# A change to a kernel

A Trainium2 kernel in raw Bass. Each change is traced through the code before it is run; then its result is given, and at the end why.

## The inputs

From the reference program:

~~~python
D_MODEL = 1024
BATCH = 1
SEQ = 128
DEPTH = 2
DEC_BATCH = 1
DEC_SEQ = 128
PAST_LEN = 128
F32 = jnp.float32
GRID_W = 64
HEAD_DIM = 64
HEADS_PER_GROUP = D_MODEL // (4 * HEAD_DIM)
MIX_WIDTH = 4 * HEADS_PER_GROUP * HEAD_DIM
WIN_HEADS = HEADS_PER_GROUP
WIN_KV_HEADS = WIN_HEADS // 2
WINDOW = 128
BLOCK = 128
DIFF_HEADS = HEADS_PER_GROUP
DIFF_HALF = HEAD_DIM // 2
MLA_HEADS = HEADS_PER_GROUP
MLA_Q_RANK = 3 * D_MODEL // 16
MLA_KV_RANK = D_MODEL // 8
MLA_NOPE = HEAD_DIM
MLA_ROPE = HEAD_DIM // 2
MLA_VDIM = HEAD_DIM
NA_HEADS = HEADS_PER_GROUP
NA_ROWS = 8
NA_COLS = 16
D_FF = ((8 * D_MODEL // 3 + 127) // 128) * 128
N_EXPERTS = 8
TOP_K = 2
D_FF_EXPERT = 7 * D_MODEL // 2
ROPE_THETA = 10000.0
EPS = 1e-6
NEG_INF = -1e30
DENSE_KEY_LIMIT = 2048
Q_BLOCK = 128
IN_WIDTH = sum(IN_SIZES)
kernel_name = 'hybrid_diffusion_parallel_heads_step'
~~~

The reference program's inputs, by name, type and shape:

~~~text
x_prompt: float32 [1, 128, 1024]
x_sample: float32 [1, 128, 1024]
cache_win_k: float32 [1, 2, 2, 128, 64]
cache_win_v: float32 [1, 2, 2, 128, 64]
cache_diff_k: float32 [1, 2, 4, 128, 64]
cache_diff_v: float32 [1, 2, 4, 128, 64]
cache_mla_ckv: float32 [1, 2, 128, 128]
cache_mla_kpe: float32 [1, 2, 128, 32]
cache_na_k: float32 [1, 2, 4, 128, 64]
cache_na_v: float32 [1, 2, 4, 128, 64]
c: float32 [1, 1024]
c_ctx: float32 [1024]
w_ada: float32 [2, 1024, 6144]
b_ada: float32 [2, 6144]
norm_mix_pre: float32 [2, 1024]
norm_mix_post: float32 [2, 1024]
norm_ffn_pre: float32 [2, 1024]
norm_ffn_post: float32 [2, 1024]
w_in: float32 [2, 1024, 2400]
w_o: float32 [2, 1024, 1024]
win_sink: float32 [2, 4]
diff_lq1: float32 [2, 32]
diff_lk1: float32 [2, 32]
diff_lq2: float32 [2, 32]
diff_lk2: float32 [2, 32]
diff_subln: float32 [2, 64]
mla_q_norm: float32 [2, 192]
mla_kv_norm: float32 [2, 128]
mla_wuq: float32 [2, 192, 384]
mla_wukv: float32 [2, 128, 512]
na_rpb: float32 [2, 4, 15, 31]
ffn_w_gate: float32 [1, 1024, 2816]
ffn_w_up: float32 [1, 1024, 2816]
ffn_w_down: float32 [1, 2816, 1024]
moe_router: float32 [1, 1024, 8]
moe_w_gate: float32 [1, 8, 1024, 3584]
moe_w_up: float32 [1, 8, 1024, 3584]
moe_w_down: float32 [1, 8, 3584, 1024]
~~~

## The kernel

This version passes the check below. Parts that the changes do not touch are left out, as marked.

~~~python
import math
from contextlib import ExitStack
import numpy as np
import concourse.bass as bass
from concourse import mybir
F32 = mybir.dt.float32
F32R = mybir.dt.float32r
I32 = mybir.dt.int32
ALU = mybir.AluOpType
ACT = mybir.ActivationFunctionType
AX = mybir.AxisListType.X
P = 128
# ... lines 13 to 22 left out
NE = 8
# ... lines 24 to 32 left out
CAP = P
# ... lines 34 to 147 left out
def y0_count(l, which, j=0):
    return 3 if which else 3 * l + j + 1
def y1_end(l, which, j=0):
    return FFN_U + 3 * NFF if which else wo_u(l, j) + 2
def sq_count(l, which, s, j=0):
    return 6 * l + 4 * which + (s if which else 2 * j + s) + 1
def bcast_row(src, l, n, parts=P):
    return bass.AP(tensor=src.tensor, offset=l * n, ap=[[0, parts], [1, n]])
def program(nc, ins, outs):
# ... lines 157 to 160 left out
    with ExitStack() as ctx:
# ... lines 162 to 170 left out
        region = sb("region", [P, REGION])
# ... lines 172 to 236 left out
        rt = region[:, 8960:9152].rearrange("p (a b) -> p a b", a=12)
# ... lines 238 to 267 left out
        m_done = sem("moe_done")
# ... lines 269 to 276 left out
        psq, prs, x_upd = (sem(n) for n in ("post_sq", "post_rstd", "x_updated"))
        g_T, g_evac, g_out = (sem(n) for n in ("gate_T", "gate_T_evac", "gate_stored"))
        g_in = [sem("gate_rows0"), sem("gate_rows1")]
# ... lines 280 to 283 left out
        m_y0, m_y1, m_c, m_acc = (sem(n) for n in ("moe_y_half0", "moe_y_half1", "moe_comb", "moe_acc"))
# ... lines 285 to 287 left out
        pool_step, act_step, dve_step = sem("pool_step"), sem("act_step"), sem("dve_step")
# ... lines 289 to 375 left out
        def _(sp):
# ... lines 377 to 468 left out
            with sp.If(n > CAP):
# ... lines 470 to 477 left out
        def _(pool):
            steps = [0]
            def link(i):
                steps[0] += 1
                i.then_inc(pool_step, 1)
                pool.wait_ge(pool_step, steps[0])
# ... lines 484 to 499 left out
            def post_half(l, s):
                o = 24 + 3 * (4 * l + s)
                pool.wait_ge(psq, sq_count(l, 0, s, 0))
                link(pool.tensor_scalar(stat[:, 120 + o // 3:121 + o // 3], stat[:, o:o + 1], D * EPS, None, ALU.add))
            def post_rstd(l, which, s):
                q = 4 * l + 2 * which + s
                o = 24 + 3 * q
                pool.wait_ge(psq, sq_count(l, which, s, 1))
# ... lines 508 to 640 left out
        def _(act):
# ... lines 642 to 653 left out
            steps = [0]
            def link(i):
                steps[0] += 1
                i.then_inc(act_step, 1)
                act.wait_ge(act_step, steps[0])
# ... lines 659 to 728 left out
            def post_half(l, s, j):
                q = 4 * l + s
                n = sq_count(l, 0, s, j)
                y_done(l, 0, s, j)
                if n > 1:
                    act.wait_ge(psq, n - 1)
                act.activation(junk[:, 0:512], ps[:, 2 + 2 * s + j, :], ACT.Square,
                               accum_out=stat[:, 24 + 3 * q + j:25 + 3 * q + j]).then_inc(psq, 1)
            def post_sq(l, which, s):
                q = 4 * l + 2 * which + s
                act.wait_ge(psq, sq_count(l, 1, s) - 1)
                if q < 6:
                    y_done(l, 1, s)
                    src, dst = ps[:, 2 + 2 * s:4 + 2 * s, :], junk.rearrange("p (a b) -> p a b", a=2)
                else:
                    src, dst = acc[s], junk
                act.activation(dst, src, ACT.Square, accum_out=stat[:, 24 + 3 * q:25 + 3 * q]).then_inc(psq, 1)
# ... lines 746 to 775 left out
            def route():
# ... lines 777 to 783 left out
                act.activation(rt[:, 11, 8:10], rt[:, 11, 6:8], ACT.Exp).then_inc(r_exp, 1)
                act.activation(rt[:, 9, 0:1], rt[:, 11, 6:7], ACT.Copy).then_inc(m_sil, 1)
# ... lines 786 to 865 left out
            for l in range(DEPTH):
# ... lines 867 to 883 left out
                else:
                    for s in range(2):
                        post_sq(0, 1, s)
# ... lines 887 to 891 left out
                    norm_hi(1, 0, 0)
                    norm_scale(1, 0, 1)
                    norm_h(1, 0, 1)
                    norm_hi(1, 0, 1)
                    rows(1, 2)
                    act.wait_ge(out_ctx[0], NOUT)
                def c_sq(s):
                    act.wait_ge(win_evac[s], NWIN * l + NWIN - 1)
                    o, r = 192 * s, 48 + 6 * (2 * l + s)
                    act.activation(xn[:, 0, o:o + QR], proj[s][:, CQ:CQ + QR], ACT.Square, accum_out=stat[:, r:r + 1])
                    act.activation(otmp[:, 128 * s:128 * s + P], proj[s][:, CKV:CKV + P], ACT.Square,
                                   accum_out=stat[:, r + 1:r + 2]).then_inc(csq, 1)
                for j in range(NWIN):
                    split_to(min(win_u(l, j) + 3, win_u(l, NWIN)) if l else (6, 7, 8, 9, 10)[j])
                    if j == NWIN - 1:
                        c_sq(1)
                    act.wait_ge(win_mm0, NWIN * l + j + 1)
                    for dst, src in proj_copies(0, j):
                        last = act.activation(dst, src, ACT.Copy)
                    last.then_inc(win_evac[0], 1)
                    if j == NWIN - 2:
                        c_sq(0)
                        act.activation(kp4[0].rearrange("p (h d) -> p h d", h=4),
                                       proj[0][:, KPE:KPE + 32].unsqueeze(1).to_broadcast([P, 4, 32]), ACT.Copy).then_inc(kp4_ready[0], 1)
                    split_to(min(win_u(l, j) + 4, win_u(l, NWIN)) if l else (6, 7, 8, 10, 10)[j])
                split_to(wo_u(l, 0) + 1)
                for s, step in FIRST_BY[0]:
                    prep(l, s, step)
                exps(l, 0)
                act.wait_ge(lam_s, l + 1)
                act.activation(lam[:, 2:4], lam[:, 0:2], ACT.Exp).then_inc(lam_e, 1)
                rows(l, 2 + l)
                exps(l, 1)
                for i in range(10):
                    if i % 2:
                        probs_T_keys1(l, i)
                    if i < 8 and (i % 2, LATER[i // 2]) in LATER_BY[0]:
                        prep(l, i % 2, LATER[i // 2])
                    if i + 2 < 10:
                        exps(l, i + 2)
                    if l == 0 and i == 3:
                        rows(0, 3)
                    if i == 7:
                        split_to(wo_u(l, 0) + 3)
                gate_cols(l, 0, 6)
                if l == 0:
                    rows(0, 4)
                for s in range(2):
                    act.wait_ge(oT, 2 * l + s + 1)
                    act.activation(x_hi[:, s, :].rearrange("p (a b) -> p a b", a=2), o_T(s), ACT.Copy).then_inc(o_hi, 1)
                    if l and s == 0:
                        rows(1, 4)
                post_half(l, 0, 0)
                split_to(wo_u(l, 0) + 4)
                post_half(l, 1, 0)
                act.wait_ge(out_ctx[l], NOUT)
                if l == 0:
                    split_to(wo_u(l, 2) + 2)
                post_half(l, 0, 1)
                norm_sq(l, 1, 0)
                if l:
                    post_half(l, 1, 1)
                norm_scale(l, 1, 0)
                if l == 0:
                    post_half(l, 1, 1)
                if l:
                    norm_sq(l, 1, 1)
                norm_h(l, 1, 0)
                if l == 0:
                    norm_hi(l, 1, 0)
                    norm_sq(l, 1, 1)
                norm_scale(l, 1, 1)
                rows(l, 5)
                norm_h(l, 1, 1)
                if l == 0:
                    norm_hi(l, 1, 1)
                    rows(1, 1)
                    split_to(FFN_U + 3)
                    ffn()
            route()
# ... lines 972 to 982 stand in the diff
            def link(i):
                steps[0] += 1
                i.then_inc(dve_step, 1)
                dve.wait_ge(dve_step, steps[0])
            def lo(t, c):
                dve.wait_ge(hi_done, 6 * t + (c + 1))
                if prev_in_slot(c) is not None:
                    dve.wait_ge(used, 6 * t + prev_in_slot(c) + 1)
                n = slice(0, width(c))
                dve.tensor_sub(split_lo(c, n), raw[:, raw_of(c) % NRAW, n], split_hi(c, n)).then_inc(lo_done, 1)
            def split_to(end):
                for u in range(split[0], end):
                    lo(0, u)
                split[0] = max(split[0], end)
            def b2(v, n):
                return v.unsqueeze(2).to_broadcast([P, v.shape[1], n])
            link(dve.memset(cond[:, :, :, :], 0.0))
            dve.wait_ge(cond_T, 1)
            for i in range(2):
                last = dve.tensor_copy(cond[:, :, i, 2 * i:2 * i + 2], ps[:, 6, 0:16].rearrange("p (s k) -> p k s", s=2))
            last.then_inc(cond_ready, 1)
            def init_columns():
                dve.wait_ge(init_T, 1)
                dve.tensor_scalar(gcol[:, :, :, :], ps[:, 2, 0:64].rearrange("p (a l k) -> p a l k", a=4, l=DEPTH), math.sqrt(D), None, ALU.mult)
                dve.tensor_copy(bcol[:, :, :, :], ps[:, 2, 128:224].rearrange("p (l a k) -> p l a k", l=DEPTH, a=6)).then_inc(init_cols, 1)
                dve.wait_ge(init_cols, 1)
            sections = [0]
            def section(l, k):
                sections[0] += 1
                assert SECTIONS[sections[0] - 1] == (l, k)
                dve.wait_ge(col_T, sections[0])
                src = col_ps(l, k).rearrange("p (t i s) -> p i t s", i=2, s=2)
                def col(v):
                    return v.rearrange("p (i t) -> p i t", i=2).unsqueeze(3).to_broadcast([P, 2, 4, 2])
                def two(v):
                    return v.rearrange("p (i t) s -> p i t s", i=2)
                if l == 0 and k < 2:
                    n = slice(4 - 4 * k, 8 - 4 * k)
                    dve.tensor_tensor(mod[:, 0, 0, n, :], src[:, 1], b2(bcol[:, 0, 0, n], 2), ALU.add)
                    link(dve.tensor_tensor(mtmp[:, n, :], src[:, 0], b2(bcol[:, 0, 1, n], 2), ALU.add))
                    dve.scalar_tensor_tensor(out=mod[:, 0, 1, n, :], in0=mtmp[:, n, :], scalar=1.0, in1=b2(gcol[:, 0, 0, n], 2),
                                             op0=ALU.add, op1=ALU.mult).then_inc(mod_ready, 1)
                elif k % 3 == 0:
                    dve.tensor_tensor(two(mod[:, l, k, :, :]), src, col(bcol[:, l, k, :]), ALU.add).then_inc(mod_ready, 1)
                else:
                    link(dve.tensor_tensor(two(mtmp[:, :, :]), src, col(bcol[:, l, k, :]), ALU.add))
                    g = gcol[:, {1: 0, 2: 1, 4: 2, 5: 3}[k], l, :]
                    dve.scalar_tensor_tensor(out=mod[:, l, k, :, :], in0=mtmp[:, :, :], scalar=1.0 if k % 3 == 1 else 0.0,
                                             in1=b2(g, 2), op0=ALU.add, op1=ALU.mult).then_inc(mod_ready, 1)
                dve.wait_ge(mod_ready, sections[0])
            def norm_h(l, which, s):
                q = 4 * l + 2 * which + s
                h = h_of(l, which)[s]
                dve.wait_ge(nT, 2 * q + 1)
                for k in range(4):
                    last = dve.tensor_scalar(h[:, P * k:P * k + P], ps[:, T_bank(l, which, s), P * k:P * k + P],
                                             mod[:, l, 3 * which + 1, k, s:s + 1], mod[:, l, 3 * which, k, s:s + 1],
                                             ALU.mult, ALU.add)
                last.then_inc(nh[0], 1)
            def norm_lo(l, which, s, halves=(0, 1)):
                q = 4 * l + 2 * which + s
                for h in halves:
                    n = slice(512 * h, 512 * h + 512)
                    dve.wait_ge(nhi, half_count(q, h))
                    dve.tensor_sub(x_lo[:, s, n], h_of(l, which)[s][:, n], x_hi[:, s, n]).then_inc(nlo, 1)
            def rope(v, g, w):
                cc, sc = (C_COS64, C_SIN64) if w == 64 else (C_COS32, C_SIN32)
                n = g * w
                t1, t2 = xn[:, 1, 0:n], xn[:, 1, 512:512 + n]
                cos = cst[:, cc:cc + w].unsqueeze(1).to_broadcast([P, g, w])
                sin = cst[:, sc:sc + w].rearrange("p (a b m) -> p a b m", a=2, b=2)
                v4 = v.rearrange("p (g a b m) -> p g a b m", g=g, a=2, b=2)
                t4 = t2.rearrange("p (g a b m) -> p g a b m", g=g, a=2, b=2)
                for a in range(2):
                    for h in range(2):
                        dve.tensor_tensor(t4[:, :, a, h, :], v4[:, :, a, 1 - h, :],
                                          sin[:, a, h, :].unsqueeze(1).to_broadcast([P, g, w // 4]), ALU.mult)
                link(dve.tensor_tensor(t1.rearrange("p (g w) -> p g w", g=g), v.rearrange("p (g w) -> p g w", g=g), cos, ALU.mult))
                return dve.tensor_tensor(v, t1, t2, ALU.add)
            def prep(l, step):
# ... lines 1063 to 1081 left out
                t4 = t2.rearrange("p (g a b m) -> p g a b m", g=4, a=2, b=2)
                for a in range(2):
                    for h in range(2):
                        dve.tensor_tensor(t4[:, :, a, h, :], v4[:, :, a, 1 - h, :],
                                          sin[:, a, h, :].unsqueeze(1).to_broadcast([P, 4, 8]), ALU.mult)
                link(dve.tensor_tensor(t1.rearrange("p (g w) -> p g w", g=4), v.rearrange("p (g w) -> p g w", g=4),
                                       cst[:, C_COS32:C_COS32 + 32].unsqueeze(1).to_broadcast([P, 4, 32]), ALU.mult))
                return dve.tensor_tensor(v, t1, t2, ALU.add)
            def soft_pre(l, i):
                it, s = ITEMS[i // 2], i % 2
                sc = SCALE[it]
                v = score_view(s)
                dve.wait_ge(scores, 10 * l + i + 1)
                mx, nb = sm[:, s, 0:4], sm[:, s, 4:8]
                if it == "D" and s == 1:
                    pv = probs(i)
                    for a in range(2):
                        dve.scalar_tensor_tensor(out=pv[:, 2 * a:2 * a + 2, 0:P], in0=v[:, 2 * a:2 * a + 2, 0:P], scalar=sc,
                                                 in1=bm.rearrange("p (b a k) -> p a b k", b=2, a=2)[:, a], op0=ALU.mult, op1=ALU.add)
                    link(dve.tensor_scalar(pv[:, :, P:2 * P], v[:, :, P:2 * P], sc, None, ALU.mult))
                    link(dve.tensor_reduce(mx, pv, AX, ALU.max))
                    dve.tensor_scalar(nb, mx, -1.0, None, ALU.mult).then_inc(sm_bias, 1)
                    return
                link(dve.tensor_reduce(mx, v, AX, ALU.max))
                if it != "A":
                    dve.tensor_scalar(nb, mx, -sc, None, ALU.mult).then_inc(sm_bias, 1)
                    return
                sink = par[:, R_SINK:R_SINK + 4]
                link(dve.scalar_tensor_tensor(out=sm[:, s, 24:28], in0=mx, scalar=sc, in1=sink, op0=ALU.mult, op1=ALU.max))
                dve.tensor_scalar(nb, sm[:, s, 24:28], -1.0, None, ALU.mult).then_inc(sm_bias, 1)
                dve.tensor_sub(sm[:, s, 12:16], sink, sm[:, s, 24:28]).then_inc(sink_d, 1)
            def soft_diff(l, i):
                s = i % 2
                nk = nk_of(s)
                dve.wait_ge(o_evac, 10 * l + i - 1)
                dve.wait_ge(probs_ready, 10 * l + i + 1)
                link(dve.reciprocal(sm[:, s, 20:24], sm[:, s, 8:12]))
                link(dve.scalar_tensor_tensor(out=sm[:, s, 24:26], in0=sm[:, s, 8:12:2], scalar=lam[:, 4:5], in1=sm[:, s, 21:24:2],
                                              op0=ALU.mult, op1=ALU.mult))
                for h in range(2):
                    last = dve.scalar_tensor_tensor(out=probs(i)[:, 2 * h, 0:nk], in0=probs(i)[:, 2 * h + 1, 0:nk],
                                                    scalar=sm[:, s, 24 + h:25 + h], in1=probs(i)[:, 2 * h, 0:nk],
                                                    op0=ALU.mult, op1=ALU.add)
                last.then_inc(diff_ready, 1)
            def soft_T(l, i):
                s = i % 2
                n = 2 * P if ITEMS[i // 2] in ("B0", "B1") else 4 * P
                dve.wait_ge(pT, 10 * l + i + 1)
                dve.tensor_copy(pt_sb[0][:, 0:n], ps[:, 0, 0:n]).then_inc(pt_evac, 1)
                if ITEMS[i // 2] in ("B0", "B1"):
                    return
                if ITEMS[i // 2] == "A":
                    dve.wait_ge(sink_e, 2 * l + s + 1)
                    link(dve.tensor_add(sm[:, s, 8:12], sm[:, s, 8:12], sm[:, s, 16:20]))
                link(dve.reciprocal(sm[:, s, 20:24], sm[:, s, 8:12]))
            def soft_out(l, i):
                it, s = ITEMS[i // 2], i % 2
                n = 10 * l + i + 1
                dve.wait_ge(o_mm, n)
                if it not in ("B0", "B1"):
                    xo = xn[:, s, O_COL[it]:O_COL[it] + 256]
                    if it == "A":
                        dve.tensor_tensor(xo.rearrange("p (h d) -> p h d", h=4), out_view(s).rearrange("p (h d) -> p h d", h=4),
                                          b2(sm[:, s, 20:24], HD), ALU.mult).then_inc(o_evac, 1)
                    else:
                        dve.tensor_tensor(xo.rearrange("p (b a d) -> p a b d", b=2, a=2), out_view(s).rearrange("p (a b d) -> p a b d", a=2, b=2),
                                          sm[:, s, 20:24].rearrange("p (a b) -> p a b", a=2).unsqueeze(3).to_broadcast([P, 2, 2, HD]),
                                          ALU.mult).then_inc(o_evac, 1)
                    return
                o = out_view(s)[:, 0:P].rearrange("p (h d) -> p h d", h=2)
                ob = xn[:, s, O_COL[it]:O_COL[it] + P].rearrange("p (h d) -> p h d", h=2)
                dve.tensor_tensor(ob, o, b2(sm[:, s, 20:24:2], HD), ALU.mult).then_inc(o_evac, 1)
                dve.wait_ge(o_evac, n)
                if it == "B1":
                    o4 = xn[:, s, 256:512]
                    link(dve.tensor_mul(otmp[:, :], o4, o4))
                    st = 72 + 12 * (2 * l + s)
                    dve.tensor_reduce(stat[:, st:st + 4], otmp[:, :].rearrange("p (h d) -> p h d", h=4), AX,
                                      ALU.add).then_inc(dsq, 1)
            def out_lo(l, s):
                dve.wait_ge(o_hi, 2 * l + s + 1)
                dve.tensor_sub(x_lo[:, s, :].rearrange("p (a b) -> p a b", a=2), o_T(s),
# ... lines 1164 to 1170 stand in the diff
                if j is None:
                    link(dve.tensor_mul(g, y, g))
                else:
                    link(dve.tensor_mul(g[:, j, :], y[:, j, :], g[:, j, :]))
            def residual(l, which, s):
                q = 4 * l + 2 * which + s
                dve.wait_ge(prs, q + 1)
                dve.scalar_tensor_tensor(out=x[:, s, :], in0=xn[:, s, :], scalar=stat[:, 26 + 3 * q:27 + 3 * q], in1=x[:, s, :],
                                         op0=ALU.mult, op1=ALU.add).then_inc(x_upd, 1)
            def ffn():
                def hidden(f):
                    dve.wait_ge(f_sil, f + 1)
                    dve.tensor_mul(hid.rearrange("p (s n) -> p s n", s=2), ps[:, 6:8, 256:512],
                                   sil.rearrange("p (s n) -> p s n", s=2)).then_inc(f_h, 1)
                def h_rest(f):
                    dve.wait_ge(f_hi, f + 1)
                    dve.tensor_sub(h_lo[:, :], ps[:, 0, :], h_hi[:, :]).then_inc(f_lo, 1)
                def block(t, c, f, begun=False, middle=None):
                    if not begun:
                        lo(t, c)
                    lo(t, c + 1)
                    h_rest(f)
                    if middle is not None:
                        section(*middle)
                    lo(t, c + 2)
                    hidden(f + 1)
                hidden(0)
                for f in range(NFF - 1):
                    block(0, FFN_U + 2 + 3 * f, f, begun=f == 0, middle={0: (0, 5), 3: (1, 1)}.get(f))
                split[0] = FFN_U + 2 + 3 * (NFF - 1)
                split_to(FFN_U + 3 * NFF)
                split_to(win_u(1, 0) + 1)
                h_rest(NFF - 1)
                split_to(win_u(1, 0) + 2)
            def route():
                R = [rt[:, i, :].rearrange("p (s e) -> p s e", s=2) for i in range(8)]
                col = [rt[:, 11, 2 * i:2 * i + 2] for i in range(8)]
                logit, eq, sel1, sel2, rest, mask, wt, tmp = R
                m1, t, m2, dm, ex, g1, g2, mx = col
                rev = cst[:, C_REV8:C_REV8 + 8].unsqueeze(1).to_broadcast([P, 2, NE])
                def first_max(sel, v, m):
                    link(dve.tensor_reduce(m, v, AX, ALU.max))
                    link(dve.tensor_tensor(eq, v, b2(m, NE), ALU.is_equal))
                    link(dve.tensor_tensor(eq, eq, rev, ALU.mult))
                    link(dve.tensor_reduce(t, eq, AX, ALU.max))
                    link(dve.tensor_tensor(sel, eq, b2(t, NE), ALU.is_equal))
                dve.wait_ge(r_mm, 1)
                link(dve.tensor_copy(logit, ps[:, 2, 0:16].rearrange("p (s e) -> p s e", s=2)))
                first_max(sel1, logit, m1)
                link(dve.scalar_tensor_tensor(out=rest, in0=sel1, scalar=-3.0e38, in1=logit, op0=ALU.mult, op1=ALU.add))
                first_max(sel2, rest, m2)
                dve.tensor_sub(dm, m2, m1)
                dve.tensor_add(mask, sel1, sel2).then_inc(r_diff, 1)
                dve.wait_ge(m_h, 1)
                dve.wait_ge(r_pos, 1)
                for s in range(2):
                    last = dve.scalar_tensor_tensor(out=tmp[:, s, :], in0=ps[:, 3, 8 * s:8 * s + 8], scalar=1.0,
                                                    in1=mask[:, s, :], op0=ALU.add, op1=ALU.mult)
                link(last)
                link(dve.tensor_scalar(pos[:, 0, :, 0:NE], tmp, 1.0, None, ALU.subtract))
                picks_of(0, 1).then_inc(m_pick, 1)
                dve.tensor_scalar(pos[:, 1, :, 0:NE], tmp, 1.0 + CAP, None, ALU.subtract)
                link(dve.tensor_reduce(mx[:, 0:1], ps[:, 3, 16:24], AX, ALU.max))
                dve.tensor_copy(flag[:, :], mx[:, 0:1]).then_inc(r_ready, 1)
                split_to(MOE_U + 2)
                gathered_lo(0)
                dve.wait_ge(r_exp, 1)
                link(dve.tensor_scalar(tmp[:, 0, 0:2], ex, 1.0, None, ALU.add))
                link(dve.reciprocal(g1, tmp[:, 0, 0:2]))
                link(dve.tensor_mul(g2, ex, g1))
                link(dve.tensor_tensor(wt, sel1, b2(g1, NE), ALU.mult))
                link(dve.tensor_tensor(tmp, sel2, b2(g2, NE), ALU.mult))
                link(dve.tensor_add(comb[:, :, 0:NE], wt, tmp))
                split_to(MOE_U + 3)
            def picks(e):
                iota = cst[:, C_IOTA:C_IOTA + P]
                for s in range(2):
                    dve.tensor_scalar(pick[:, s, :], iota, pos[:, 1, s, bass.ds(e, 1)], None, ALU.is_equal)
                    last = dve.tensor_scalar(pickw[:, s, :], iota, pos[:, 1, s, bass.ds(e, 1)], comb[:, s, bass.ds(e, 1)],
                                             ALU.is_equal, ALU.mult)
# ... lines 1251 to 1256 left out
            def slot_tables():
                val = ps[:, 1, 256:256 + 2 * NE].rearrange("p (e c) -> p e c", c=2)
                t = rt[:, 7, 0:NE]
# ... lines 1260 to 1269 left out
            def moe(p):
# ... lines 1271 to 1290 left out
                def accumulate(e):
                    for s in range(2):
# ... lines 1293 to 1296 left out
                        dve.tensor_add(a, a, ps[:, 4 - 2 * s:6 - 2 * s, :]).then_inc(m_acc, 1)
# ... lines 1298 to 1346 left out
            for l in range(DEPTH):
# ... lines 1348 to 1360 left out
                else:
                    gated(0, 1, 0)
                    residual(0, 1, 0)
                    gated(0, 1, 1)
                    dve.wait_ge(nrs, 5)
                    residual(0, 1, 1)
# ... lines 1367 to 1387 left out
                        link(rope(proj[1][:, KPE:KPE + 32], 1, 32))
                        dve.wait_ge(in_layer[l], N_LAYER)
                        dve.tensor_copy(kp4[2].rearrange("p (h d) -> p h d", h=4),
                                        kcache[:, K_KPE:K_KPE + 32].unsqueeze(1).to_broadcast([P, 4, 32])).then_inc(kp4_ready[1], 1)
                        dve.tensor_copy(kp4[1].rearrange("p (h d) -> p h d", h=4),
                                        proj[1][:, KPE:KPE + 32].unsqueeze(1).to_broadcast([P, 4, 32])).then_inc(roped, 1)
                        for s in range(2):
                            dve.wait_ge(crs, 2 * l + s + 1)
                            r = 48 + 6 * (2 * l + s)
                            for o, n, g, c in ((CQ, QR, R_QN, 4), (CKV, P, R_KVN, 5)):
                                v = proj[s][:, o:o + n]
                                last = dve.scalar_tensor_tensor(out=v, in0=v, scalar=stat[:, r + c:r + c + 1], in1=par[:, g:g + n],
                                                                op0=ALU.mult, op1=ALU.mult)
                            last.then_inc(cnorm, 1)
                        dve.wait_ge(cnorm, 2 * l + 2)
                for i in range(2):
                    o = R_LAM + 64 * i
                    last = dve.tensor_tensor_reduce(out=xn[:, 1, 512 + 32 * i:544 + 32 * i], in0=par[:, o:o + 32], in1=par[:, o + 32:o + 64],
                                                    scale=1.0, scalar=0.0, op0=ALU.mult, op1=ALU.add, accum_out=lam[:, i:i + 1])
                last.then_inc(lam_s, 1)
                for step in ("A", "B0", "B1", "D"):
                    prep(l, step)
                soft_pre(l, 0)
                soft_pre(l, 1)
                for step in ("BM", "C1"):
                    prep(l, step)
                dve.wait_ge(lam_e, l + 1)
                link(dve.scalar_tensor_tensor(out=lam[:, 4:5], in0=lam[:, 3:4], scalar=-lam_init, in1=lam[:, 2:3],
                                              op0=ALU.add, op1=ALU.subtract))
                link(dve.tensor_scalar(par[:, R_SUB:R_SUB + 64], par[:, R_SUB:R_SUB + 64], (1.0 - lam_init) * math.sqrt(HD), None, ALU.mult))
                for i in range(10):
                    soft_T(l, i)
                    if i + 1 < 10 and ITEMS[(i + 1) // 2] in ("B0", "B1"):
                        soft_diff(l, i + 1)
                    if i + 2 < 10:
                        soft_pre(l, i + 2)
                    if i in (1, 3):
                        prep(l, LATER[i // 2])
                    if i in ITEM_COLS[l]:
                        section(*ITEM_COLS[l][i])
                    if i == 9:
                        split_to(wo_u(l, 0) + 2)
                        out_lo(l, 0)
                    soft_out(l, i)
                    if i in (6, 7):
                        s = i - 6
                        n = 2 * l + s
                        dve.wait_ge(drs, n + 1)
                        o4 = xn[:, s, 256:512].rearrange("p (h d) -> p h d", h=4)
                        st = 80 + 12 * n
                        link(dve.tensor_tensor(o4, o4, b2(stat[:, st:st + 4], HD), ALU.mult))
                        dve.tensor_tensor(o4, o4, par[:, R_SUB:R_SUB + 64].unsqueeze(1).to_broadcast([P, 4, HD]),
                                          ALU.mult).then_inc(o_ready, 1)
                split_to(wo_u(l, 0) + 3)
                out_lo(l, 1)
                section(l, 4)
                gated(l, 0, 0, 0)
                split_to(wo_u(l, 0) + 4)
                gated(l, 0, 1, 0)
                if l == 0:
                    split_to(wo_u(l, 2) + 2)
                gated(l, 0, 0, 1)
                residual(l, 0, 0)
                gated(l, 0, 1, 1)
                if l:
                    residual(l, 0, 1)
                dve.wait_ge(out_ctx[l], NOUT)
                norm_h(l, 1, 0)
                if l == 0:
                    residual(l, 0, 1)
                    norm_lo(l, 1, 0)
                    split_to(wo_u(l, 2) + 2)
                norm_h(l, 1, 1)
                if l == 0:
                    norm_lo(l, 1, 1)
                    split_to(FFN_U + 3)
                    ffn()
            section(1, 5)
            split_to(MOE_U + 1)
            route()
# ... lines 1468 to 1480 stand in the diff
                pe.wait_ge(hi_done, 6 * t + (c + 1))
                for out, xh, xl, w, start, stop in tiles:
                    pe.matmul(out, xh, split_hi(c, w), start=start, stop=False, skip_group_check=True)
                    last = pe.matmul(out, xl, split_hi(c, w), start=False, stop=False, skip_group_check=True)
                last.then_inc(hi_used, 1)
                pe.wait_ge(lo_done, 6 * t + (c + 1))
                for out, xh, xl, w, start, stop in tiles:
                    last = pe.matmul(out, xh, split_lo(c, w), start=False, stop=stop, skip_group_check=True)
                last.then_inc(used, 1)
            def products_of(s, c, tiles, ready=None):
                if s == 0:
                    pe.wait_ge(hi_done, c + 1)
                for i, (out, xh, xl, w, start, stop) in enumerate(tiles):
                    if ready is not None and 2 * i % len(tiles) == 0:
                        ready(2 * i // len(tiles))
                    pe.matmul(out, xh, split_hi(c, w), start=start, stop=False, skip_group_check=True)
                    last = pe.matmul(out, xl, split_hi(c, w), start=False, stop=False, skip_group_check=True)
                if s:
                    last.then_inc(hi_used, 1)
                else:
                    pe.wait_ge(lo_done, c + 1)
                for out, xh, xl, w, start, stop in tiles:
                    last = pe.matmul(out, xh, split_lo(c, w), start=False, stop=stop, skip_group_check=True)
                if s:
                    last.then_inc(used, 1)
                return last
            def xcols(s, k):
                return x_hi[:, s, P * k:P * k + P], x_lo[:, s, P * k:P * k + P]
            pe.wait_ge(in_cst, 16)
            pe.wait_ge(cond_silu, 1)
            pe.transpose(ps[:, 6, 0:16], rows_s, ident(16)).then_inc(cond_T, 1)
            def ada(l, n):
                at, i, first, last_of = section_of(l, n)
                r, h, m = AT["ada", l, n], n % 2, SECTIONS.index(at)
                if first:
                    same = [i for i in range(m) if row_bank(i) == row_bank(m)]
                    if same:
                        pe.wait_ge(row_evac, same[-1] + 1)
                    if row_bank(m) == 1:
                        pe.wait_ge(mod_ready, m)
                pe.wait_ge(raw_in[r % NRAW], 16 * (r // NRAW + 1))
                for kt in range(4):
                    last = pe.matmul(row_ps(m)[CG * kt:CG * kt + CG, :], cond[:, 4 * h + kt, i, :],
                                     raw[:, r % NRAW, 512 * kt:512 * kt + 512], start=first, stop=last_of)
                last.then_inc(ada_used, 1)
            def columns(l, k):
                m = SECTIONS.index((l, k))
                pe.wait_ge(row_evac, m + 1)
                if m:
                    pe.wait_ge(mod_ready, m)
                for kt in range(4):
                    last = pe.matmul(col_ps(l, k)[:, 4 * kt:4 * kt + 4], mrow[:, m % 2, P * kt:P * kt + P],
                                     cst[:, C_SEL:C_SEL + 4], start=True, stop=True)
                last.then_inc(col_T, 1)
            def cols(k, n):
                return slice(n * k, n * k + n)
            def norm_T(l, which, s):
                q = 4 * l + 2 * which + s
                for k in range(KT):
                    if k % 4 == 0:
                        pe.wait_ge(nxn, 2 * q + k // 4 + 1)
                    last = pe.transpose(ps[:, T_bank(l, which, s) + k // 4, cols(k % 4, P)], xn[:, s, cols(k, P)], ident())
                    if k % 4 == 3:
                        last.then_inc(nT, 1)
            def norm_ready(l, which, s, h):
                q = 4 * l + 2 * which + s
                pe.wait_ge(nhi, half_count(q, h))
                pe.wait_ge(nlo, half_count(q, h))
            def gate_cols(l, which, b):
                k = 3 * which + 2
                pe.wait_ge(mod_ready, SECTIONS.index((l, k)) + 1)
                for s in range(2):
                    last = pe.transpose(ps[0:KT, b, cols(s, P)], mod[:, l, k, :, s], ident())
                last.then_inc(g_T, 1)
            prep_last = {}
            def prep(l, s, step):
                b, nk = prep_bank(s, step), nk_of(s)
                if b in prep_last:
                    prep_evac_wait(pe, *prep_last[b])
                prep_last[b] = (l, s, step)
# ... lines 1561 to 1624 left out
            def item_scores(l, i):
                it, s = ITEMS[i // 2], i % 2
                nk, v = nk_of(s), score_view(s)
                if i < 2:
                    for at in (((0, "A"), (0, "B0")), ((1, "A"), (1, "B1"), (0, "B1")))[s]:
                        prep_evac_wait(pe, l, *at)
# ... lines 1631 to 1814 left out
            def route():
# ... lines 1816 to 1832 left out
                mask = [rt[:, 5, cols(s, NE)] for s in range(2)]
# ... lines 1834 to 1838 left out
            def moe(p):
# ... lines 1840 to 1929 left out
                def expert(e, first, last=False):
# ... lines 1931 to 1945 left out
                    if p:
                        pe.wait_ge(m_acc, 2 * e + 2)
# ... lines 1948 to 1969 left out
                else:
                    pe.wait_ge(m_acc, 2)
# ... lines 1972 to 2042 left out
            with pe.If(n > CAP):
# ... lines 2044 to 2065 left out
~~~

## The check

Each version is built for the chip and then run in the instruction-level simulator with its race detector on. The run must end, and the outputs must be finite and agree with the reference within bounds. A version can fail by a data race, a semaphore race, a deadlock, NaN or inf, wrong values, a read of memory that it has not written, or a refusal by the build. The simulator fills memory that was never written with NaN and refuses most reads of bytes that still belong to an earlier tile.

## Change 1, to the kernel above

~~~diff
--- before.py
+++ after.py
@@ -972,11 +972,15 @@
             moe(0)
             act.wait_ge(r_ready, 1)
             n = act.value_load(flag[0:1, 0:1], min_val=0, max_val=2 * P)
+            with act.If(n < CAP + 1):
+                for s in range(2):
+                    act.wait_ge(m_acc, s + 1)
+                    post_sq(1, 1, s)
             with act.If(n > CAP):
                 moe(1)
-            act.wait_ge(m_done, 1)
-            for s in range(2):
-                post_sq(1, 1, s)
+                act.wait_ge(m_done, 1)
+                for s in range(2):
+                    post_sq(1, 1, s)
         @block.vector
         def _(dve):
             steps, split = [0], [0]
@@ -1164,7 +1168,8 @@
                                x_hi[:, s, :].rearrange("p (a b) -> p a b", a=2)).then_inc(o_lo, 1)
             def gated(l, which, s, j=None):
                 q = 4 * l + 2 * which + s
-                dve.wait_ge(psq, sq_count(l, which, s, j))
+                if q < 6:
+                    dve.wait_ge(psq, sq_count(l, which, s, j))
                 dve.wait_ge(g_in[s], 16 * (2 * l + which + 1))
                 g = xn[:, s, :].rearrange("p (a b) -> p a b", a=2)
                 y = ps[:, 2 + 2 * s:4 + 2 * s, :] if q < 6 else acc[s].rearrange("p (a b) -> p a b", a=2)
@@ -1468,13 +1473,20 @@
             moe(0)
             dve.wait_ge(r_ready, 1)
             n = dve.value_load(flag[0:1, 0:1], min_val=0, max_val=2 * P)
+            at = steps[0]
+            with dve.If(n < CAP + 1):
+                for s in range(2):
+                    gated(1, 1, s)
+                for s in range(2):
+                    residual(1, 1, s)
+            steps[0] = at
             with dve.If(n > CAP):
                 moe(1)
-            dve.memset(rt[:, 10, :], 0.0).then_inc(m_done, 1)
-            for s in range(2):
-                gated(1, 1, s)
-            for s in range(2):
-                residual(1, 1, s)
+                dve.memset(rt[:, 10, :], 0.0).then_inc(m_done, 1)
+                for s in range(2):
+                    gated(1, 1, s)
+                for s in range(2):
+                    residual(1, 1, s)
         @block.tensor
         def _(pe):
             def products(t, c, tiles):
~~~

### Trace

1. The diff, hunk by hunk.
 - Act tail: a new `If(n < CAP + 1)` branch waits `m_acc >= s + 1` and runs `post_sq(1, 1, s)`. The `m_done` wait and the old `post_sq` pair move inside `If(n > CAP)`. It touches `acc[s]`, `junk`, `stat`, `psq`.
 - `gated`: the wait on `psq` is made only for `q < 6`. For q = 6, 7 only `g_in[s]` is waited on. It touches `xn[:, s]` and `acc[s]`.
 - Vector tail: a new `If(n < CAP + 1)` branch with `gated` and `residual`, with `steps[0]` saved and restored. The `m_done` memset of `rt[:, 10, :]` and the other `gated`/`residual` set move inside `If(n > CAP)`.

2. Are the branches complementary? `n` lies in 0..256 and CAP = 128. `n < 129` and `n > 128` cover every integer once. Act and Vector load the same `flag` after `r_ready >= 1`, so both engines take the same side. This closes.

3. Does Act hang in the small branch? The only printed increment is `dve.tensor_add(a, a, ps[:, 4 - 2 * s:6 - 2 * s, :]).then_inc(m_acc, 1)`, once per s. The PE's second-pass wait `pe.wait_ge(m_acc, 2 * e + 2)` gives 2 at e = 0, 4 at e = 1 and 16 at e = 7. That fits a count of 2 left by `moe(0)`, as does `pe.wait_ge(m_acc, 2)`. The calls of `accumulate` are left out. On this reading, value 1 means `acc[0]` is complete and value 2 means `acc[1]` is complete. All increments come from one engine in order, so Act's threshold has one meaning. No hang and no semaphore race appear here.

4. Does a missing `m_done` increment strand anyone when n <= 128? The printed waiter is `act.wait_ge(m_done, 1)`, now in the large branch beside the increment's own branch. No other printed line waits on it. In the large branch the increment is 1 and the wait is 1. Closed for the printed lines.

5. The `psq` chain. `sq_count(1,1,0)` = 6 + 4 + 0 + 1 = 11 and `sq_count(1,1,1)` = 12. `post_sq(1,1,0)` waits for 10, which is `sq_count(1,0,1,1)` = 6 + 0 + 3 + 1. `post_sq(1,1,1)` waits for 11. Only one branch executes, so `psq` ends at 12 and the Pool's `post_rstd` waits of 11 and 12 can be met. `residual` waits `prs >= 7` and `>= 8`, so the statistic is ready before it is read. Removing the wait in `gated` takes nothing from that use.

6. The `dve_step` count. Let `at` = K. In the small branch each `gated` makes one `link`, so the waits are K + 1 and K + 2 and the increments reach the same values. `steps[0] = at` returns the Python counter to K before the large branch is built. There `moe(1)` starts from K as before and the two links follow it. Nothing on Vector follows the second branch. No threshold is unreachable and none is duplicated at run time.

7. Act's accesses in the small branch. `src, dst = acc[s], junk` for q = 6 and 7. `acc[0]` is written by Vector before `m_acc` = 1 and `acc[1]` before `m_acc` = 2. Act's second write of `junk` follows `psq >= 11`, its own first completion. Vector's `gated` reads `acc[s]` too, and two reads do not conflict. `gated` writes `xn[:, s]`, which Act does not read here. Whether `junk` shares bytes with a buffer of the expert pass is in left-out lines, so nothing is concluded from that.

8. Vector's accesses in the small branch, traced as an instruction stream with `moe(0)` finished:
 - `tensor_add` into `acc[0]`, `m_acc` to 1
 - `tensor_add` into `acc[1]`, `m_acc` to 2
 - `dve.wait_ge(r_ready, 1)`, met long before in `route`
 - `value_load` of `flag`, the branch
 - `dve.wait_ge(g_in[0], 64)`, since 16 * (2 + 1 + 1) = 64
 - `link(dve.tensor_mul(g, y, g))` with y = `acc[0]`.
 Which wait orders the last read behind the first write? `r_ready` was incremented in `route`, before the sums. `g_in[0]` is a DMA load of gate rows and the printed lines give it no tie to the sums. The link's own wait stands after the multiply that reads.

9. How was this pair ordered before? The memset after the sums raised `m_done`, Act waited for it, squared `acc[0]` and raised `psq` to 11, and `gated` waited for `psq >= 11`. That round trip through Act was the edge from the write of `acc[0]` to Vector's read. The removed line is exactly its last leg. Act now waits on `m_acc` in the small branch, but Vector no longer waits on Act before the multiply.

10. Is queue order on Vector enough? The Trainium skill (VectorE: DVE Perf Modes) says that the DRAIN does not make a same-engine read-after-write safe, and that a semaphore is what the vendor's compiler uses. It also says one intervening Vector op removed the stale reads in its measurements. Here the add into `acc[1]` does intervene for s = 0, so the silicon might return right values. That is an observed timing, not an ordering edge, and the check has a race detector. The kernel's own discipline matches an explicit edge everywhere: `link` waits after each producer, `dve.wait_ge(mod_ready, sections[0])` follows Vector's own increment, and Act even waits `psq, n - 1` on itself before it overwrites `junk`.

11. Could another wait close it? For s = 1, `acc[1]` is covered: the link of `gated(1,1,0)` waits for a later Vector completion, which follows both sums. For s = 0 no such link stands before it in the printed lines. A wait for the PE's combine between the two sums would not prove `acc[0]` written, since the PE does not depend on that add in the first pass as printed. The tail of Vector's `moe` is left out, so a link behind the final accumulate cannot be excluded, though all printed `m_acc` waits belong to PE and Act.

12. The large branch. The last sums of `moe(1)` are followed by the memset of `rt[:, 10, :]`, whose increment only Act waits for, and then by `gated(1,1,0)` with only `g_in[0]`. The same unordered pair on `acc[0]` stands there, so the choice of branch does not rescue the version.

13. Operands: `acc[s]`, `xn` and `junk` are used in the same instruction forms as before, and no PSUM operand is new. A build refusal has no ground.

14. Weighing: branches, counters, `psq` and `m_acc` thresholds all close. What remains is the write of `acc[0]` by the accumulate against its read by `gated(1, 1, 0)`, both on Vector, with the only printed ordering wait removed. It is met on every schedule as a missing edge. The forecast is a data race on `acc[0]`, with the left-out end of `moe` as the main doubt.

Verdict before the run: it fails with a data race (chance of passing: 27 in 100).

### Result

The version failed with a data race.

~~~text
RaceCondition: Single-core race (core 0)
READ(region) without proper synchronization with prior op WRITE(region) which is DVE instruction #984, but this READ is only synchronized with DVE instructions through #983.
Prior Instruction I-4003 : DVE TensorTensor wait:S[moe_sum_loaded]>=32 out=[dt.float32@region_set+6144:[[11904, 128], [1, 1024]]] in=[dt.float32@region_set+6144:[[11904, 128], [1, 1024]], dt.float32@ps_set+2048:[[4096, 128], [1, 1024]]] op=AluOpType.add  update:S[moe_acc]++1
Current Instruction I-4020 : DVE TensorTensor wait:S[gate_rows0]>=64 out=[dt.float32@xn_set:[[2048, 128], [1, 1024]]] in=[dt.float32@region_set+6144:[[11904, 128], [1, 1024]], dt.float32@xn_set:[[2048, 128], [1, 1024]]] op=AluOpType.mult  update:S[dve_step]++1
~~~

## Trying a fix

Steps 8, 9 and 14 found this: #984 (I-4003) is the `moe_acc` add into `acc[0]`, and I-4020 the multiply behind `gate_rows0` >= 64, covered only through #983. Vector must wait on `m_acc` and, for step 12's twin, on `m_done`.

~~~diff
--- before.py
+++ after.py
@@ -1476,4 +1476,5 @@
             at = steps[0]
             with dve.If(n < CAP + 1):
+                dve.wait_ge(m_acc, 2)
                 for s in range(2):
                     gated(1, 1, s)
@@ -1484,4 +1485,5 @@
                 moe(1)
                 dve.memset(rt[:, 10, :], 0.0).then_inc(m_done, 1)
+                dve.wait_ge(m_done, 1)
                 for s in range(2):
                     gated(1, 1, s)
~~~

In the small branch a count of 2 on `m_acc` covers both sums before `gated` reads `acc[0]`. In the large branch the completed memset covers all earlier Vector work. Both increments precede their waits on Vector, and the count of 2 fits the printed PE waits, so no deadlock is expected. The main risk is hidden: Act now writes `junk` after `m_acc` >= 1 instead of after `m_done`, and the bytes of `junk` are in left-out lines. Chance of passing: 80 in 100.

The patched version passed the check.

With the two Vector waits added, the run ended and no race was reported. One execution takes only one of the two branches, and which branches the check ran is not printed, so the run need not have tested both waits. The patched version was not run on a chip. The patch cures the fault. At 2, the small branch also holds the `acc[0]` multiply for the `acc[1]` sum, where 1 would do for that multiply. No run tested either wait alone. The count of 2 rests on left-out calls of `accumulate`, as step 3 says.

## Why change 1 failed

The deciding rule comes from the message: queue order on Vector does not count as synchronization. The Trainium skill (VectorE: DVE Perf Modes) agrees that a same-engine read after write needs an edge. Before the change, `gated` waited for `psq` at 11, which closed a round trip: sums, memset raising `m_done`, Act's square, `psq`. The same page also measured that one intervening Vector op removes the stale read, and the `acc[1]` add intervenes here. Harm on a chip is therefore unlikely by that measurement, though it is not a guarantee; not run.

The trace in hindsight. Steps 8 and 9 decided it, and both hold. Step 3's total of 2 after `moe(0)` rested on left-out calls; the patched version waits for that count on Vector and passed, which shows that the count is reached only if the check took the small branch. Step 11's doubt about a link at the end of `moe` is settled for the reported path by the message. Step 12's second branch has the same gap in the printed lines, and the patched version closes it with `dve.wait_ge(m_done, 1)`; which branch the message comes from is not printed. Step 7's doubt about `junk` sharing bytes rested on left-out lines, and the passing run raised no race there on the path it took.

To carry over. When a wait on another engine's semaphore is dropped, check whether it also ordered the waiting engine's own earlier write before its next access to the same bytes; if so, and if no other wait or explicit drain orders that pair, wait on the increment of that write, or of a later compute instruction on the same engine, with the count each branch has reached.
